# A change to a kernel

A Trainium2 kernel in raw Bass. Each change is traced through the code before it is run; then its result is given, and at the end why.

## The inputs

From the reference program:

~~~python
D_MODEL = 2048
BATCH = 1
SEQ = 256
DEPTH = 1
DEC_BATCH = 8
DEC_SEQ = 4
PAST_LEN = 256
PAGE_SIZE = 128
RW_HEADS = 16
RW_HEAD = 64
RW_WIDTH = RW_HEADS * RW_HEAD
D_DECAY_LORA = 96
D_AAA_LORA = 96
D_GATE_LORA = 128
RW_COLS = 3 * RW_WIDTH + D_DECAY_LORA + D_AAA_LORA + D_GATE_LORA
GN_EPS = 64e-5
ATT_HEADS = 8
KV_HEADS = 2
HEAD_DIM = 128
ATT_WIDTH = ATT_HEADS * HEAD_DIM
KV_WIDTH = KV_HEADS * HEAD_DIM
IDX_HEADS = 16
IDX_DIM = 64
IDX_W_SCALE = (IDX_HEADS * IDX_DIM) ** -0.5
TOPK_MAX = 256
Q_BLOCK = 128
ROPE_THETA = 10000.0
ATT_COLS = ATT_WIDTH + 2 * KV_WIDTH + IDX_HEADS * IDX_DIM + IDX_DIM + IDX_HEADS
GATE_COLS = 2 * D_MODEL
IN_COLS = RW_COLS + ATT_COLS + GATE_COLS
D_FF = 5632
CONV_W = 3
RMS_EPS = 1e-6
kernel_name = "rwkv7_dsa_gated_hybrid_step"
~~~

The reference program's inputs, by name, type and shape:

~~~text
x_prompt: float32 [1, 256, 2048]
x_sample: float32 [8, 4, 2048]
cache_k: float32 [1, 20, 128, 2, 128]
cache_v: float32 [1, 20, 128, 2, 128]
cache_kidx: float32 [1, 20, 128, 64]
state_wkv: float32 [1, 8, 16, 64, 64]
state_shift: float32 [1, 8, 3392]
state_conv: float32 [1, 8, 2, 5632]
page_table: int32 [8, 2]
norm1: float32 [1, 2048]
w_in: float32 [1, 2048, 10128]
rw_mu: float32 [1, 3392]
rw_w0: float32 [1, 1024]
rw_w2: float32 [1, 96, 1024]
rw_a0: float32 [1, 1024]
rw_a2: float32 [1, 96, 1024]
rw_g2: float32 [1, 128, 1024]
rw_k_k: float32 [1, 1024]
rw_k_a: float32 [1, 1024]
rw_r_k: float32 [1, 1024]
rw_lnx_w: float32 [1, 1024]
rw_lnx_b: float32 [1, 1024]
p_rw: float32 [1, 1024, 2048]
p_att: float32 [1, 1024, 2048]
w_o: float32 [1, 2048, 2048]
norm2: float32 [1, 2048]
w_up: float32 [1, 2048, 11264]
conv_w: float32 [1, 3, 5632]
conv_b: float32 [1, 5632]
w_down: float32 [1, 5632, 2048]
norm_f: float32 [2048]
~~~

## The kernel

This version passes the check below. Parts that the changes do not touch are left out, as marked.

~~~python
from contextlib import ExitStack
import numpy as np
import concourse.bass as bass
from concourse import mybir
F32 = mybir.dt.float32
F32R = mybir.dt.float32r
I32 = mybir.dt.int32
ALU = mybir.AluOpType
ACT = mybir.ActivationFunctionType
AX = mybir.AxisListType
P = 128
D_MODEL = 2048
SEQ = 256
DB, DS = 8, 4
NS = DB * DS
N = SEQ + NS
# ... lines 17 to 59 left out
def constants():
# ... lines 61 to 66 left out
    c["ident"] = eye
    c["mean_ones"] = np.full((P, P), 1.0 / D_MODEL)
    c["head_ones"] = blk(HD)
    c["tri_incl"] = (blk(CH) & upi) * (0.5 * DECAY_SCALE)
    c["tri_excl"] = (blk(CH) & up) * (0.5 * DECAY_SCALE)
# ... lines 72 to 87 left out
    at, o = {}, 0
    for k, v in c.items():
        at[k] = (o, v.shape[1])
# ... lines 91 to 106 left out
    for name, half in (("head", HDIM // 2), ("idx", ID // 2)):
# ... lines 108 to 131 left out
    return main, at, att, ata
# ... lines 133 to 139 left out
(PR_MUR, PR_MUK, PR_MUV, PR_A0H, PR_KK, PR_KA, PR_RK, PR_LW, PR_LB, NPRM) = range(10)
class Steps:
    def __init__(self, eng, sem):
        self.eng, self.sem, self.n, self.base = eng, sem, 0, 0
    def mark(self, ins):
        ins.then_inc(self.sem, 1)
        self.n += 1
    def sync(self):
        self.eng.wait_ge(self.sem, self.base + self.n)
    def done(self, ins):
        self.mark(ins)
        self.sync()
# ... lines 152 to 168 left out
def build(nc, a, o):
    start = (nc.sbuf_base + 31) // 32 * 32
    end = nc.sbuf_usable_end // 32 * 32
    def size_of(shape):
        return (4 * int(np.prod(shape[1:])) + 31) // 32 * 32
    def region(offset):
        def take(name, shape, dt=F32):
            t = nc.alloc_sbuf_tensor_at(name, shape, dt, offset=take.at)
            take.at += size_of(shape)
            assert take.at <= end, (name, take.at - end)
            return t
        take.at = offset
# ... lines 181 to 191 left out
    xn_at = m.at
    XN = m("x_split", [P, 2, KT, N], F32R)
    big = m.at
# ... lines 195 to 213 left out
    M8 = m("max8", [P, 8])
    ST8 = m("softmax_stats", [P, 16])
    QZ = m("q_grouped", [P, KVH, 4, AH, DS])
    sel_at = m.at
    ACC = m("scores", [P, 2, SEQ])
    ACS = m("scores_s", [NS, KEYS_S])
    RELU = m("relu", [P, 2, 2 * SEQ + 16])
    m = region(sel_at)
    PROB = m("prob", [P, 4 * SEQ])
    PRT = m("prob_t", [P, 2 * 4 * P])
    VTOK = m("v_tok", [P, 2, KVH * HDIM])
    m = region(big + (4 * (RW_T + 8) * E + 31) // 32 * 32)
    GATES = m("gates", [P, 2 * KT, N])
    r0 = m.at
# ... lines 228 to 237 stand in the diff
    r_end = m.at
    m = region(r0)
    PEXP = m("decay_exp", [P, 3, N])
    m = region(r0)
    U1 = m("u1", [P, 4, P])
    L1 = m("l1", [P, 4, P])
    U2 = m("u2", [P, 4, P])
    L2 = m("l2", [P, 4, P])
    TT = m("t_inv", [P, 4, P])
    ML = m("m_low", [P, 4, P])
    m = region(r0)
    UM = m("u_by_request", [NS, 2, DB * HD])
    VM = m("v_by_request", [NS, 2, DB * HD])
    m = region(r_end)
    AR = m("ar", [P, 2, 2, P])
    ARS = m("ar_s", [P, 2, NS])
    BT = m("b_t", [P, N])
    KTL = m("k_t", [P, N])
    TOK = m("tok", [P, 2, 3 * P])
    TOKS = m("tok_s", [NS, 3 * P])
    MB = m("mat_b", [P, 2, 2, 2 * P])
    MK = m("mat_k", [P, 2, 2, 2 * P])
# ... lines 260 to 265 stand in the diff
    MBS = m("mat_b_s", [NS, 2, 2 * NS])
    MKS = m("mat_k_s", [NS, 2, 2 * NS])
    MLS = m("m_low_s", [NS, 2, NS])
    TS = m("t_inv_s", [NS, 2, NS])
    L2S = m("l2_s", [NS, 2, NS])
    SPR = m("state_prod", [P, 2, NS])
    RS = m("rhs_s", [NS, P])
    US = m("u_s", [NS, P])
    PRM = m("pair_params", [P, NPRM])
# ... lines 275 to 281 stand in the diff
    HN = m("h_normed", [P, KT, N])
    m = region(r0)
    H = m("h", [P, KT, N])
    MG = m("merge_tmp", [P, 4, N])
    HSQ = m("h_squares", [P, 2, N])
    HRSTD = m("h_rstd", [P, N])
    m = region(big)
    XF = m("act_split", [P, 2, FT, N], F32R)
    CPREV = m("conv_prev", [P, FT, 2 * DB])
    COUT = m("conv_out", [P, FT, 2 + 2 * DB])
    GX = m("gate_ext", [P, 2, GE])
    CV = m("conv", [P, 2, 2, CE])
    m = region(xn_at)
    H2 = m("h2", [P, KT, N])
# ... lines 296 to 305 left out
    ident, mean_ones, head_ones = cst("ident"), cst("mean_ones"), cst("head_ones")
    tri_incl, tri_excl = cst("tri_incl"), cst("tri_excl")
# ... lines 308 to 310 left out
    tris_incl, tris_excl = small[:, 3 * NS:4 * NS], small[:, 4 * NS:5 * NS]
    ms_req = small[:, 5 * NS:5 * NS + DB]
    h_spill = nc.dram_tensor("h_spill", [P, KT * N], F32, kind="Internal").ap()
    with ExitStack() as ctx:
        BK = [ctx.enter_context(nc.psum_tensor(f"bank{i}", [P, 512], F32)) for i in range(8)]
        sems = {}
        def sem(name):
            if name not in sems:
                sems[name] = ctx.enter_context(nc.semaphore(name))
            return sems[name]
        block = ctx.enter_context(nc.Block())
        mm, tr = nc.tensor.matmul, nc.tensor.transpose
        actv = nc.scalar.activation
        V = nc.vector
# ... lines 325 to 380 left out
        def _(pe):
# ... lines 382 to 385 left out
            def blocks(n, slot, ks, out, rhs, first=True, last=True, k_from=0, split_from=None):
                for k in ks:
# ... lines 388 to 392 left out
                    ins = mm(out, w, hi, start=False, stop=last and k == ks[-1], skip_group_check=True)
# ... lines 394 to 409 left out
            def fill(count):
                while count and made[0] < FIRST_COLS * KT:
                    j, k = divmod(made[0], KT)
                    todo = min(count, KT - k)
                    n = FIRST_COLS + j
                    if k == 0:
                        pe.wait_ge(sem("w_split"), n + 1)
                        pe.wait_ge(sem("unit_out"), n - 1)
                    ins = blocks(n, j % 2, range(k, k + todo), BK[j % 2][:, 0:N], XN, k == 0, k + todo == KT)
                    if k + todo == KT:
                        ins.then_inc(sem("unit_done"), 1)
                    made[0] += todo
                    count -= todo
# ... lines 423 to 425 left out
            for i, t in enumerate(ROPE_TILES):
# ... lines 427 to 430 left out
                fill(FILL_ROPE)
            for qt in range(2):
                ins = tr(BK[4][:, qt * P:(qt + 1) * P], COLS[:, T_LW, 1 + qt * P:1 + (qt + 1) * P], ident)
# ... lines 434 to 457 left out
            fill(FILL_TOPK_S)
            for n in range(4, 20):
# ... lines 460 to 466 left out
                fill(FILL_DOTS)
            pe.wait_ge(sem("v_compact"), 1)
            pe.wait_ge(sem("relu"), 20)
            for kc in range(2):
                for g in range(KVH):
                    ins = tr(BK[4][:, (kc * KVH + g) * P:(kc * KVH + g + 1) * P], RT[:, g, kc * P:(kc + 1) * P], ident)
            ins.then_inc(sem("v_t"), 1)
            fill(FILL_TOPK)
            def sample_scores(half):
# ... lines 476 to 491 left out
                for b in range(4):
                    for g in range(KVH):
                        c0 = SEQ + DS * (4 * half + b)
                        i = b * KVH + g
                        ins = tr(BK[2 + i // 4][0:DS, i % 4 * P:(i % 4 + 1) * P], RT[:, g, c0:c0 + DS], ident)
                ins.then_inc(sem("v_new_t"), 1)
            def sample_step(n, half):
# ... lines 499 to 503 left out
                tr(BK[4][:, 0:P], PROB[:, 0:P], ident)
                tr(BK[4][:, P:2 * P], PROB[:, P:2 * P], ident)
                tr(BK[4][0:DS, 2 * P:3 * P], PROB[:, 2 * P:KEYS_S], ident).then_inc(sem("p_t"), 1)
                fill(FILL_P_T)
# ... lines 508 to 531 left out
            def prompt_step(n, g):
                pe.wait_ge(sem("prob"), n + 1)
                for kc in range(2):
                    for r in range(4):
                        ins = tr(BK[4 + kc][:, r * P:(r + 1) * P], PROB[:, r * SEQ + kc * P:r * SEQ + (kc + 1) * P], ident)
                ins.then_inc(sem("p_t"), 1)
                fill(FILL_P_T)
# ... lines 539 to 551 left out
            for n, (kind, which) in enumerate(ATT_STEPS):
                fill(FILL_SCORES)
                if n + 1 < len(ATT_STEPS):
                    scores(n + 1)
                fill(FILL_SOFTMAX)
                if kind == "sample":
                    sample_step(n, which)
                else:
                    prompt_step(n, which)
            fill(FIRST_COLS * KT)
            halves = [slice(0, 64), slice(64, 128)]
            def lora_za(v):
                pe.wait_ge(sem("lora_in"), v * 16)
                lw = COLS[:, T_LW]
                for tt in range(2):
                    mm(BK[2][:, tt * P:(tt + 1) * P], lw[0:97, tt * P:(tt + 1) * P], LORA[0:97, 0, :], start=True, stop=True)
                mm(BK[2][0:NS, 2 * P:3 * P], lw[0:97, SEQ:N], LORA[0:97, 0, :], start=True,
                   stop=True).then_inc(sem("z_mm"), 1)
                mm(BK[3][:, 0:N], LORA[0:LORA_A, 1, :], COLS[0:LORA_A, T_LA, 0:N], start=True,
                   stop=True).then_inc(sem("a_mm"), 1)
            def lora_g(v):
                mm(BK[6][:, 0:N], LORA[:, 2, :], COLS[:, T_LG, 0:N], start=True, stop=True).then_inc(sem("g_mm"), 1)
# ... lines 574 to 579 stand in the diff
                    while count:
                        j, k = divmod(pos[0], KT)
                        todo = min(count, KT - k)
                        n = it * 4 + (U_GATE + j)
                        if k == 0:
                            pe.wait_ge(sem("w_split"), n + 1)
                            pe.wait_ge(sem("unit_out"), n - 1)
                        ins = blocks(n, j % 2, range(k, k + todo), BK[j % 2][:, 0:N], XN, k == 0, k + todo == KT)
                        if k + todo == KT:
                            ins.then_inc(sem("unit_done"), 1)
# ... lines 590 to 606 stand in the diff
                        tr(BK[2 + tt][:, w * P:(w + 1) * P], src[:, tt * P:(tt + 1) * P], ident)
                    ins = tr(BK[7][0:NS, w * P:(w + 1) * P], src[:, SEQ:N], ident)
                ins.then_inc(sem("tok_mm"), 1)
                for tt in range(2):
                    for e, h in enumerate(halves):
                        ins = mm(BK[5 + e][:, tt * SEQ:(tt + 1) * SEQ], BT[h, tt * P:(tt + 1) * P],
                                 AR[h, tt].rearrange("p x n -> p (x n)"), start=True, stop=True)
                ins.then_inc(sem("b_mm"), 1)
                fill(4)
                pe.wait_ge(sem("bonus"), v)
                pe.wait_ge(sem("tok_sb"), v)
                def half_mm(e, h):
                    for tt in range(2):
                        mm(BK[4][:, (tt * 2 + e) * P:(tt * 2 + e + 1) * P], AR[h, tt, 0, :], BT[h, tt * P:(tt + 1) * P],
                           start=True, stop=True)
# ... lines 622 to 626 left out
                for tt in range(2):
                    for e, h in enumerate(halves):
                        mm(BK[2 + e][:, tt * SEQ:(tt + 1) * SEQ], KTL[h, tt * P:(tt + 1) * P],
                           AR[h, tt].rearrange("p x n -> p (x n)"), start=True, stop=True)
                pe.wait_ge(sem("head0_mm"), v)
                ins = half_mm(1, halves[1])
                ins.then_inc(sem("k_mm"), 1)
                fill(4)
                def four(bank, lhs, rhs):
                    for u in range(4):
                        ins = mm(BK[bank][:, u * P:(u + 1) * P], lhs[:, u], rhs[:, u], start=True, stop=True)
                    return ins
                settle(pe)
                pe.wait_ge(sem("block16"), v)
                four(5, L1, U1)
                four(6, U1, L1).then_inc(sem("inv_mm"), 1)
                pe.wait_ge(sem("mats"), v)
# ... lines 644 to 650 stand in the diff
                four(2, U2, L2)
                four(3, L2, TT).then_inc(sem("inv_mm"), 1)
                settle(pe)
                pe.wait_ge(sem("l2s"), v)
# ... lines 655 to 666 stand in the diff
                fill(3)
                for merge in range(2):
                    pe.wait_ge(sem("inv_l"), v * 8 - 4 + merge * 2)
                    if merge == 0:
                        b0 = 2, 3, 5
                    else:
                        b0 = 6, 4, 2
# ... lines 674 to 684 stand in the diff
                    if c:
                        pe.wait_ge(sem("state"), v * 5 - 4 + c)
                    mm(BK[5][r, 0:P], AR[:, tt, 0, r], STT[:], start=True, stop=False, skip_group_check=True)
                    for e in range(2):
                        ins = mm(BK[5][r, e * 64:e * 64 + 64], MK[:, tt, e, r], TOK[:, tt, 2 * P + e * 64:2 * P + e * 64 + 64],
                                 start=False, stop=True, skip_group_check=True)
                    ins.then_inc(sem("rhs_mm"), 1)
                    mm(BK[7][:, c * CH:(c + 1) * CH], STT[:], AR[:, tt, 1, r], start=True, stop=False, skip_group_check=True)
                    for e, h in enumerate(halves):
                        mm(BK[7][h, c * CH:(c + 1) * CH], TOK[:, tt, 2 * P + e * 64:2 * P + e * 64 + 64],
                           MK[:, tt, e, P + 64 * (c % 2):P + 64 * (c % 2) + 64], start=False, stop=False,
                           skip_group_check=True)
                def u_mm(c):
                    tt, r = c // 2, halves[c % 2]
                    settle(pe)
                    pe.wait_ge(sem(f"rhs{c}"), v)
                    for e in range(2):
                        ins = mm(BK[6][r, e * 64:e * 64 + 64], TT[r, tt * 2 + e, r], RR[r, e * 64:e * 64 + 64],
                                 start=True, stop=True)
                    ins.then_inc(sem("u_mm"), 1)
                def state_mm(c):
                    tt, r = c // 2, halves[c % 2]
                    pe.wait_ge(sem("u"), v * 4 - 3 + c)
                    mm(BK[4][:, 0:P], TOK[r, tt, 0:P], UU[r, :], start=True, stop=False)
                    mm(BK[4][:, 0:P], TOK[r, tt, P:2 * P], TOK[r, tt, 2 * P:3 * P], start=False, stop=True)
                    for e, h in enumerate(halves):
                        ins = mm(BK[7][h, c * CH:(c + 1) * CH], UU[r, e * 64:e * 64 + 64],
                                 MB[r, tt, e, P + 64 * (c % 2):P + 64 * (c % 2) + 64], start=False, stop=True,
                                 skip_group_check=True)
                    ins.then_inc(sem("state_mm"), 1)
                pe.wait_ge(sem("state"), v * 5 - 4)
# ... lines 716 to 721 left out
                        ins = mm(BK[3][h, b * 8:b * 8 + 8], SIN[h, b, :], ARS[h, :, b * DS:(b + 1) * DS], start=True, stop=True)
                ins.then_inc(sem("s0_mm"), 1)
                u_mm(0)
                fill(1)
                pe.wait_ge(sem("s0"), v)
                mm(BK[2][0:NS, 0:P], SPR[:, 0, :], ident, start=True, stop=False, skip_group_check=True)
                for e in range(2):
                    ins = mm(BK[2][0:NS, e * 64:e * 64 + 64], MKS[:, e, 0:NS], TOKS[:, 2 * P + e * 64:2 * P + e * 64 + 64],
                             start=False, stop=True, skip_group_check=True)
                ins.then_inc(sem("rhs_s_mm"), 1)
                state_mm(0)
                fill(1)
                rhs_mm(1)
                settle(pe)
                pe.wait_ge(sem("rhs_s"), v)
# ... lines 737 to 747 stand in the diff
                    mm(BK[2][h, :], TOKS[:, e * 64:e * 64 + 64], UM[:, e, :], start=True, stop=False)
                    ins = mm(BK[2][h, :], TOKS[:, P + e * 64:P + e * 64 + 64], VM[:, e, :], start=False, stop=True)
                ins.then_inc(sem("state_s_mm"), 1)
                u_mm(2)
                fill(1)
                state_mm(2)
                for e, h in enumerate(halves):
                    mm(BK[7][h, SEQ:N], US[:, e * 64:e * 64 + 64], MBS[:, e, NS:2 * NS], start=True, stop=False,
# ... lines 756 to 762 stand in the diff
                    pe.wait_ge(sem("state_s_done"), v)
                    lora_za(it + 2)
                fill(1)
                u_mm(3)
                fill(1)
                state_mm(3)
                if not last:
                    lora_g(it + 2)
                fill(3)
                pe.wait_ge(sem("y"), v)
                mm(BK[5][:, 0:N], head_ones, YS[:], start=True, stop=True).then_inc(sem("y_mean"), 1)
# ... lines 774 to 787 stand in the diff
            def p_units(g):
                for j in range(4):
                    n = g * 4 + (U_P + j)
                    pe.wait_ge(sem("w_split"), n + 1)
                    if not (isinstance(g, int) and j < 2):
                        pe.wait_ge(sem("p_out"), g * 4 + (j - 1))
                    b = 2 * (j % 2)
                    if isinstance(g, int) and j == 0:
                        pe.wait_ge(sem("o_split"), 1)
                    blocks(n, j % 2, range(8, 16), BK[b + 1][:, 0:N], XN)
                    if isinstance(g, int) and j == 0:
                        pe.wait_ge(sem("o_split"), 2)
                    blocks(n, j % 2, range(0, 8), BK[b][:, 0:N], XN).then_inc(sem("unit_done"), 1)
            pe.wait_ge(sem("unit_out"), U_P)
# ... lines 802 to 848 left out
        def _(act):
# ... lines 850 to 860 left out
            def norm_root(k, rstd):
                act.wait_ge(sem("norm_ms"), k + 1)
                actv(rstd[:], rstd[:], ACT.Sqrt).then_inc(sem("norm_rms"), 1)
# ... lines 864 to 938 left out
            for n, (kind, which) in enumerate(ATT_STEPS):
                if kind == "sample":
                    sample_values(n, which)
                    act.wait_ge(sem("s_max"), n + 1)
                    actv(PROB[:, 0:KEYS_S], BK[7][:, 0:KEYS_S], ACT.Exp, bias=ST8[:, 0:1], scale=HDIM ** -0.5,
                         accum_out=ST8[:, 4:5]).then_inc(sem("exp"), 1)
                else:
                    act.wait_ge(sem("s_max"), n + 1)
                    for r in range(4):
                        ins = actv(PROB[:, r * SEQ:(r + 1) * SEQ], PROB[:, r * SEQ:(r + 1) * SEQ], ACT.Exp,
# ... lines 949 to 975 left out
            actv(COLS[0:LORA_A, T_LA, 0:N], RKV[0:LORA_A, 1, :], ACT.Copy)
            actv(COLS[:, T_LG, 0:N], RKV[:, 2, :], ACT.Tanh, scale=0.5).then_inc(sem("lora_act"), 1)
            act.wait_ge(sem("att_out"), 4 * 16)
            def lora_out(v):
                act.wait_ge(sem("z_mm"), v)
                actv(LDT[:, 0:2, :].rearrange("p t f -> p (t f)"), BK[2][:, 0:2 * P], ACT.Tanh, scale=0.5)
                actv(LDT[0:NS, 2, :], BK[2][0:NS, 2 * P:3 * P], ACT.Tanh, scale=0.5).then_inc(sem("z_tanh"), 1)
                act.wait_ge(sem("a_mm"), v)
                if not (isinstance(v, int) and v == 1):
                    act.wait_ge(sem("u"), v * 4 - 4)
                act.wait_ge(sem("prm"), v)
                actv(AG[:], BK[3][:, 0:N], ACT.Tanh, bias=PRM[:, PR_A0H:PR_A0H + 1], scale=0.5).then_inc(sem("a_tanh"), 1)
            def kk_square(it, v):
                act.wait_ge(sem("rkv"), v)
# ... lines 990 to 998 stand in the diff
                    n = it * 4 + (U_GATE + j)
                    act.wait_ge(sem("unit_done"), n + 1)
# ... lines 1001 to 1045 stand in the diff
            act.wait_ge(sem("unit_done"), U_P)
            actv(XN[:, 0, 8:16, :], COLS[:, T_Q:T_Q + 8, 0:N], ACT.Copy).then_inc(sem("o_hi"), 1)
            act.wait_ge(sem("pair_done"), 1 + PAIRS)
            actv(XN[:, 0, 0:8, :], COLS[:, 0:8, 0:N], ACT.Copy).then_inc(sem("o_hi"), 1)
            act.wait_ge(sem("sout_done"), 16 * PAIRS)
            act.wait_ge(sem("stout_done"), 32 * PAIRS)
            act.dma_start(H[:], a["x"]).then_inc(sem("h_in"), 16)
            act.wait_ge(sem("o_split"), 2)
            xmv = XM[:].rearrange("p x (g j) n -> p x g j n", j=4)
            hv = H[:].rearrange("p (g j) n -> p g j n", j=4)
            def p_units(g):
                for j in range(4):
                    n = g * 4 + (U_P + j)
                    if isinstance(g, int):
                        dst = XM[:, 0, j, :]
# ... lines 1061 to 1065 left out
                    actv(dst, MG[:, 2 * (j % 2), :], ACT.Copy, scale=0.5).then_inc(sem("merge_hi"), 1)
# ... lines 1067 to 1131 left out
        def _(pool):
# ... lines 1133 to 1162 left out
            pool.memset(STT[:], 0.0).then_inc(sem("state"), 1)
            pool.dma_start(LORA[:], a["lora"][0]).then_inc(sem("lora_in"), 16)
            pool.dma_start(SIN[:], a["state_s"][0]).then_inc(sem("sin_in"), 16)
            def pair(it, last):
                v = it + 1
                n = it * 4 + U_GATE
                split_lo(pool, n + 2, 0)
                if not last:
                    pool.wait_ge(sem("g_mm"), v)
                    pool.dma_start(LORA[:], rows3(a["lora"][bass.ds(it + 1, 1)])).then_inc(sem("lora_in"), 16)
                split_lo(pool, n + 3, 1)
                split_lo(pool, n + 4, 0)
                pool.wait_ge(sem("state_s_done"), v)
                dst = a_or(o["wkv_s"], it)
                pool.dma_start(dst, SIN[:]).then_inc(sem("sout_done"), 16)
                pool.wait_ge(sem("state"), v * 5)
                for e, h in enumerate((slice(0, 64), slice(64, 128))):
                    pool.dma_start(a_or(o["wkv_p"], it)[h, :], STT[h, h]).then_inc(sem("stout_done"), 16)
                split_lo(pool, n + 5, 1)
                pool.wait_ge(sem("sout_done"), v * 16)
                if not last:
                    pool.dma_start(SIN[:], rows3(a["state_s"][bass.ds(it + 1, 1)])).then_inc(sem("sin_in"), 16)
                pool.wait_ge(sem("stout_done"), v * 32)
                if not last:
                    pool.tensor_tensor(STT[:], ident, ident, ALU.subtract).then_inc(sem("state"), 1)
# ... lines 1188 to 1194 left out
            with pool.Fori(0, PAIRS - 1) as it:
                pair(it, False)
            pair(PAIRS - 1, True)
        @block.vector
        def _(dve):
            st = Steps(dve, sem("dve_step"))
            dve.wait_ge(sem("norms_in"), 16)
            def norm(k, rstd, src, dst, gain, split):
# ... lines 1203 to 1205 left out
                st.done(V.reciprocal(rstd[:], rstd[:]))
# ... lines 1207 to 1232 left out
            for i, t in enumerate(ROPE_TILES):
                kind = "head" if t < T_V else "idx"
                dve.wait_ge(sem("rot"), i + 1)
                V.tensor_tensor(RT[:, 0, :], BK[2 + i % 2][:, 0:TE], acst("sin_" + kind), ALU.mult).then_inc(sem("rot_used"), 1)
                st.done(V.tensor_tensor(RT[:, 1, :], COLS[:, t, 1:E], acst("cos_" + kind), ALU.mult))
                dve.wait_ge(sem("rot_used"), i + 1)
                st.mark(V.tensor_tensor(COLS[:, t, 0:SEQ], RT[:, 0, 0:SEQ], RT[:, 1, 0:SEQ], ALU.add))
# ... lines 1240 to 1254 left out
            def select(scores, topk, bias, causal):
                m8 = M8[0:scores.shape[0], :]
                while topk > 0:
                    st.done(V.max(m8, scores))
                    if topk < 8:
                        st.done(V.memset(m8[:, topk:8], MARK))
                    st.done(V.match_replace(scores, m8, scores, MARK))
                    topk -= 8
                st.done(V.tensor_scalar(scores, scores, MARK / 2, -BIGNEG, ALU.is_lt, ALU.mult))
                return V.scalar_tensor_tensor(bias, scores, BIGNEG, causal, ALU.add, ALU.add)
            dve.wait_ge(sem("mixed"), 4)
            st.done(V.tensor_tensor(ACS[:], BK[6][0:NS, 0:KEYS_S], acst("causal_s", NS), ALU.add))
            st.done(select(ACS[:], TOPK_S, BIASS[:], acst("causal_s", NS)))
            dve.wait_ge(sem("wi_sb"), 1)
            for n in range(4, 20):
                qt, i = divmod(n - 4, 8)
                dve.wait_ge(sem("relu"), n + 1)
                for par in range(2):
# ... lines 1273 to 1276 left out
                    st.done(ins) if par == 0 else None
                ins.then_inc(sem("relu_used"), 1)
                dve.wait_ge(sem("relu_used"), n - 3)
            for qt in range(2):
                ins = select(ACC[:, qt, :], TOPK_P, BIASP[:, qt, :], acst("causal")[:, qt * SEQ:(qt + 1) * SEQ])
                if qt == 0:
                    st.done(ins)
# ... lines 1284 to 1292 left out
            for n, (kind, which) in enumerate(ATT_STEPS):
# ... lines 1294 to 1296 left out
                if kind == "sample":
                    st.done(V.tensor_reduce(ST8[:, 1:2], BK[7][:, 0:KEYS_S], AX.X, ALU.max, negate=True))
# ... lines 1299 to 1302 left out
                    st.done(V.reciprocal(ST8[:, 8:9], ST8[:, 4:5]))
# ... lines 1304 to 1313 left out
                st.done(V.reciprocal(ST8[:, 8:12], ST8[:, 4:8]))
# ... lines 1315 to 1329 left out
            def mix(src, dst, mu):
                st.done(mix_diff(src))
# ... lines 1332 to 1343 left out
            st.done(V.memset(COLS[LORA_W:LORA_W + 1, T_LW, 0:N], 1.0))
            st.done(V.tensor_scalar(COLS[:, T_LG, 0:N], COLS[:, T_LG, 0:N], 0.5, 0.5, ALU.mult, ALU.add))
            V.tensor_scalar(PRM_ALL[:, :, PR_A0H], PRM_ALL[:, :, PR_A0H], 0.5, None, ALU.mult).then_inc(sem("pair_done"), 1)
            dve.wait_ge(sem("pair_done"), 1)
            def params(it):
                V.tensor_copy(PRM[:], step(PRM_ALL[:, bass.ds(it, 1), :])).then_inc(sem("prm"), 1)
            def columns(it):
                return rwv[:, :, bass.ds(it, 1), :].rearrange("p j o e -> p (j o) e")
            def kk_max(v):
                dve.wait_ge(sem("kk_sum"), v)
                V.tensor_scalar(SQK[:], BK[4][:, 0:N], 1e-24, None, ALU.max).then_inc(sem("kk_max"), 1)
            def decay_and_a(v):
                dve.wait_ge(sem("z_tanh"), v)
                V.tensor_scalar(LDT[:, 0:2, :], LDT[:, 0:2, :], 1.0, None, ALU.add)
                V.tensor_scalar(LDT[0:NS, 2, :], LDT[0:NS, 2, :], 1.0, None, ALU.add).then_inc(sem("decay_tok"), 1)
# ... lines 1359 to 1370 stand in the diff
                st.done(V.reciprocal(SQK[:], SQK[:]))
                st.mark(V.scalar_tensor_tensor(KKN[:], k_, prm(PR_KK), SQK[:], ALU.mult, ALU.mult))
                st.done(V.tensor_scalar(KP[:], AG[:], 1.0, prm(PR_KA), ALU.subtract, ALU.mult))
                st.done(V.scalar_tensor_tensor(KP[:], KP[:], 1.0, k_, ALU.add, ALU.mult))
                V.scalar_tensor_tensor(SQK[:], r_, prm(PR_RK), KP[:], ALU.mult, ALU.mult).then_inc(sem("rkr"), 1)
                st.done(V.tensor_tensor(AG[:], KKN[:], AG[:], ALU.mult))
                dve.wait_ge(sem("decay"), v)
                def two(x):
                    return x[:, 0:SEQ].rearrange("p (t n) -> p t n", t=2)
                p, pi, px = PEXP[:, 0, :], PEXP[:, 1, :], PEXP[:, 2, :]
                V.scalar_tensor_tensor(AR[:, :, 0, :], two(KKN), -1.0, two(px), ALU.mult, ALU.mult)
                V.scalar_tensor_tensor(ARS[:, 0, :], KKN[:, SEQ:N], -1.0, px[:, SEQ:N], ALU.mult, ALU.mult)
                V.tensor_tensor(AR[:, :, 1, :], two(r_), two(p), ALU.mult)
                V.tensor_tensor(ARS[:, 1, :], r_[:, SEQ:N], p[:, SEQ:N], ALU.mult)
                V.tensor_tensor(BT[:], AG[:], pi, ALU.mult)
                V.tensor_copy(PC[:, 0:NCH], p[:, CH - 1:SEQ:CH])
                V.tensor_copy(PC[:, NCH:], p[:, SEQ + DS - 1:N:DS])
# ... lines 1388 to 1393 stand in the diff
                dve.wait_ge(sem("b_mm"), v)
                for e in range(2):
                    bank = BK[5 + e][:].rearrange("p (t f) -> p t f", t=2)
                    V.tensor_tensor(MB[:, :, e, :], bank, spread(m_ab, 1, [P, 2, 2 * P]), ALU.mult)
                    ins = V.tensor_tensor(U1[:, e::2, :], bank[:, :, 0:P], spread(m16u, 1, [P, 2, P]), ALU.mult)
                st.done(ins)
                V.tensor_tensor(TT[:], U1[:], spread(ident, 1, [P, 4, P]), ALU.add)
                dve.wait_ge(sem("k_mm"), v)
                bank = BK[4][:].rearrange("p (u f) -> p u f", u=4)
                V.tensor_tensor(L1[:], bank, spread(m16l, 1, [P, 4, P]), ALU.mult).then_inc(sem("block16"), 1)
                V.tensor_copy(ML[:], bank)
                for e in range(2):
                    bank = BK[2 + e][:].rearrange("p (t f) -> p t f", t=2)
                    V.tensor_tensor(MK[:, :, e, :], bank, spread(m_ab, 1, [P, 2, 2 * P]), ALU.mult)
                bank = BK[7][0:NS]
                st.mark(V.tensor_tensor(MBS[:], bank[:, 0:128].rearrange("p (e f) -> p e f", e=2), spread(ms_ab, 1, [NS, 2, 2 * NS]), ALU.mult))
                V.tensor_tensor(MKS[:], bank[:, 128:256].rearrange("p (e f) -> p e f", e=2), spread(ms_ab, 1, [NS, 2, 2 * NS]), ALU.mult)
                st.sync()
                V.tensor_tensor(TS[:], MBS[:, :, 0:NS], spread(ident[0:NS, 0:NS], 1, [NS, 2, NS]), ALU.add)
                V.tensor_tensor(MLS[:], bank[:, 256:320].rearrange("p (e f) -> p e f", e=2), spread(ms_l, 1, [NS, 2, NS]),
                                ALU.mult).then_inc(sem("mats"), 1)
                dve.wait_ge(sem("mats"), v)
                def grid(bank):
                    return BK[bank][:].rearrange("p (u f) -> p u f", u=4)
                def inv(k):
                    dve.wait_ge(sem("inv_mm"), v * 8 - 8 + k)
                def add_t(bank, k):
                    V.tensor_tensor(TT[:], TT[:], grid(bank), ALU.add).then_inc(sem("inv_l"), 1)
# ... lines 1422 to 1427 left out
                V.tensor_copy(L1[:], grid(2))
                add_t(3, 2)
                dve.wait_ge(sem("ts_mm"), v)
                V.tensor_tensor(TS[:], TS[:], BK[7][0:NS, 2 * NS:4 * NS].rearrange("p (e f) -> p e f", e=2),
                                ALU.add).then_inc(sem("ts"), 1)
                inv(3)
                V.tensor_tensor(U1[:], ML[:], spread(m32l, 1, [P, 4, P]), ALU.mult)
                add_t(6, 3)
                inv(4)
                add_t(4, 4)
                for merge in range(2):
                    inv(5 + 2 * merge)
                    V.tensor_copy(L2[:], grid((3, 4)[merge])).then_inc(sem("inv_l"), 1)
                    if merge == 0:
# ... lines 1442 to 1447 stand in the diff
                    r = halves[c % 2]
                    dve.wait_ge(sem("rhs_mm"), v * 4 - 3 + c)
                    V.tensor_copy(RR[r, :], BK[5][r, 0:P]).then_inc(sem(f"rhs{c}"), 1)
                    dve.wait_ge(sem("state"), v * 5 - 4 + c)
                    st.mark(V.tensor_scalar(STP[:], STT[:], PC[:, c:c + 1], None, ALU.mult))
                def u(c):
                    r = halves[c % 2]
                    dve.wait_ge(sem("u_mm"), v * 4 - 3 + c)
                    V.tensor_copy(UU[r, :], BK[6][r, 0:P]).then_inc(sem("u"), 1)
                def state(c):
                    st.sync()
                    dve.wait_ge(sem("state_mm"), v * 4 - 3 + c)
                    for h in halves:
                        ins = V.scalar_tensor_tensor(STT[h, h], BK[4][h, h], PC[h, c:c + 1], STP[h, h], ALU.mult, ALU.add)
                    ins.then_inc(sem("state"), 1)
# ... lines 1463 to 1466 left out
                state(0)
                rhs(1)
                dve.wait_ge(sem("u_s_mm"), v)
                st.done(V.tensor_copy(US[:], BK[3][0:NS, 0:P]))
                req = spread(ms_req, 2, [NS, DB, HD])
                for e in range(2):
                    for dst, val in ((UM, US[:, e * HD:(e + 1) * HD]), (VM, TOKS[:, 2 * P + e * HD:2 * P + (e + 1) * HD])):
                        ins = V.tensor_tensor(dst[:, e, :].rearrange("p (b f) -> p b f", b=DB), spread(val, 1, [NS, DB, HD]),
                                              req, ALU.mult)
                ins.then_inc(sem("u_s"), 1)
                u(1)
                state(1)
                rhs(2)
                u(2)
                dve.wait_ge(sem("state_s_mm"), v)
                st.done(V.tensor_tensor(SIN[:], SIN[:], BK[2][:].rearrange("p (b f) -> p b f", b=DB), ALU.add))
                V.tensor_tensor(SIN[:], SIN[:], spread(PC[:, NCH:], 2, [P, DB, HD]), ALU.mult).then_inc(sem("state_s_done"), 1)
                state(2)
                rhs(3)
                u(3)
                state(3)
                V.tensor_copy(YS[:, 0:SEQ], BK[7][:, 0:SEQ])
                dve.wait_ge(sem("s0"), v)
                V.tensor_tensor(YS[:, SEQ:N], BK[7][:, SEQ:N], SPR[:, 1, :], ALU.add).then_inc(sem("y"), 1)
                if not last:
                    st.mark(mix_diff(columns(it + 1)))
                dve.wait_ge(sem("y"), v)
                dve.wait_ge(sem("y_mean"), v)
                V.scalar_tensor_tensor(YS[:], BK[5][:, 0:N], -1.0 / HD, YS[:], ALU.mult, ALU.add).then_inc(sem("y_centred"), 1)
                if not last:
                    st.sync()
                    dve.wait_ge(sem("prm"), it + 2)
                    mix_add(columns(it + 1), RKV, PRM).then_inc(sem("rkv"), 1)
                dve.wait_ge(sem("y_var"), v)
                V.tensor_scalar(YQ[:], BK[5][:, 0:N], 1.0 / HD, GN_EPS, ALU.mult, ALU.add).then_inc(sem("y_var_sb"), 1)
# ... lines 1502 to 1507 stand in the diff
                st.done(V.tensor_scalar(YS[:], YS[:], PRM_LN[:, 0:1], PRM_LN[:, 1:2], ALU.mult, ALU.add))
                st.done(V.tensor_tensor(YS[:], YS[:], step(rwv[:, 1, bass.ds(it, 1), 0:N]), ALU.add))
                dve.wait_ge(sem("g_sb"), v)
                V.tensor_tensor(step(rwv[:, 0, bass.ds(it, 1), 0:N]), YS[:], step(rwv[:, 2, bass.ds(it, 1), 0:N]),
                                ALU.mult).then_inc(sem("pair_done"), 1)
            params(0)
            dve.wait_ge(sem("prm"), 1)
# ... lines 1515 to 1520 stand in the diff
            for i, (x, t) in enumerate(((8, T_Q), (0, 0))):
                dve.wait_ge(sem("o_hi"), i + 1)
                V.tensor_tensor(XN[:, 1, x:x + 8, :], COLS[:, t:t + 8, 0:N], XN[:, 0, x:x + 8, :].bitcast(F32),
                                ALU.subtract).then_inc(sem("o_split"), 1)
            dve.wait_ge(sem("w_split"), U_P + 2)
            xmv = XM[:].rearrange("p x (g j) n -> p x g j n", j=4)
            hv = H[:].rearrange("p (g j) n -> p g j n", j=4)
            def p_units(g):
                for j in range(4):
                    n = g * 4 + (U_P + j)
                    m1 = g * 4 + (j + 1)
                    b, s0 = 2 * (j % 2), 2 * (j % 2)
                    if isinstance(g, int):
                        ga, gb, hi, lo = GATES[:, j, :], GATES[:, KT + j, :], XM[:, 0, j, :], XM[:, 1, j, :]
# ... lines 1535 to 1571 left out
            def up_pair(g, j):
# ... lines 1573 to 1581 left out
                st.done(V.tensor_copy(hist[:, :, 0:2], prev.rearrange("p (b f) -> p b f", f=2)))
                dve.wait_ge(sem("gate_out"), p1)
                c = CV[:, j, 0, :]
                st.done(V.tensor_scalar(c, gx[:, 0:CE], cf[:, 0:1], cf[:, 3:4], ALU.mult, ALU.add))
                st.done(V.scalar_tensor_tensor(c, gx[:, 1:1 + CE], cf[:, 1:2], c, ALU.mult, ALU.add))
# ... lines 1587 to 1702 left out
~~~

## The check

Each version is built for the chip and then run in the instruction-level simulator with its race detector on. The run must end, and the outputs must be finite and agree with the reference within bounds. A version can fail by a data race, a semaphore race, a deadlock, NaN or inf, wrong values, a read of memory that it has not written, or a refusal by the build. The simulator fills memory that was never written with NaN and refuses most reads of bytes that still belong to an earlier tile.

## Change 1, to the kernel above

~~~diff
--- before.py
+++ after.py
@@ -228,10 +228,8 @@
     m = region(r0)
     DIFF = m("diff", [P, 3, TE])
     RKV = m("rkv", [P, 3, N])
-    YS = nc.alloc_sbuf_tensor_at("y", [P, N], F32, offset=m.at)
     KKN = m("kk_unit", [P, N])
     AG = m("a_gate", [P, N])
-    YQ = nc.alloc_sbuf_tensor_at("y_sq", [P, N], F32, offset=m.at)
     KP = m("k_mixed", [P, N])
     SQK = m("squares_k", [P, N])
     LDT = m("decay_tok", [P, 3, P])
@@ -260,6 +258,7 @@
     LORA = m("lora", [P, 3, P])
     SIN = m("state_s", [P, DB, HD])
     STT = m("state", [P, P])
+    YS = nc.alloc_sbuf_tensor_at("y", [P, N], F32, offset=m.at)
     STP = m("state_decayed", [P, P])
     RR = m("rhs", [P, P])
     UU = m("u", [P, P])
@@ -275,7 +274,7 @@
     PRM_LN = m("pair_params_ln", [P, 2])
     ROOT = m("root_table", [P, 1])
     PC = m("chunk_decay", [P, NCH + DB])
-    print("SPARE", end - m.at)
+    YQ = m("y_sq", [P, N])
     m = region(big)
     XM = m("merged_split", [P, 2, KT, N], F32R)
     m = region(big)
@@ -574,6 +573,17 @@
             def kk_sum(v):
                 pe.wait_ge(sem("kk_sq"), v)
                 mm(BK[4][:, 0:N], head_ones, SQK[:], start=True, stop=True).then_inc(sem("kk_sum"), 1)
+            def log_decay(v):
+                pe.wait_ge(sem("decay_tok"), v)
+                pe.wait_ge(sem("g_sb"), v)
+                for bank, tri, tris in ((5, tri_incl, tris_incl), (6, tri_excl, tris_excl)):
+                    for tt in range(2):
+                        mm(BK[bank][:, tt * P:(tt + 1) * P], LDT[:, tt, :], tri, start=True, stop=True)
+                    ins = mm(BK[bank][:, SEQ:N], LDT[0:NS, 2, :], tris, start=True, stop=True)
+                ins.then_inc(sem("log_decay"), 1)
+            def bonus_mm(v):
+                pe.wait_ge(sem("rkr"), v)
+                mm(BK[4][:, 0:N], head_ones, SQK[:], start=True, stop=True).then_inc(sem("bonus_mm"), 1)
             def pair(it, last=False):
                 pos = [0]
                 def fill(count):
@@ -590,17 +600,7 @@
                         pos[0] += todo
                         count -= todo
                 v = it + 1
-                fill(6)
-                pe.wait_ge(sem("decay_tok"), v)
-                pe.wait_ge(sem("g_sb"), v)
-                for bank, tri, tris in ((5, tri_incl, tris_incl), (6, tri_excl, tris_excl)):
-                    for tt in range(2):
-                        mm(BK[bank][:, tt * P:(tt + 1) * P], LDT[:, tt, :], tri, start=True, stop=True)
-                    ins = mm(BK[bank][:, SEQ:N], LDT[0:NS, 2, :], tris, start=True, stop=True)
-                ins.then_inc(sem("log_decay"), 1)
-                fill(6)
-                pe.wait_ge(sem("rkr"), v)
-                mm(BK[4][:, 0:N], head_ones, SQK[:], start=True, stop=True).then_inc(sem("bonus_mm"), 1)
+                fill(2)
                 pe.wait_ge(sem("ar_ready"), v)
                 for w, src in enumerate((BT, KTL, RKV[:, 2, :])):
                     for tt in range(2):
@@ -644,7 +644,7 @@
                 for e in range(2):
                     ins = mm(BK[7][0:NS, e * 32:e * 32 + 32], MBS[:, e, 0:NS], MLS[:, e, :], start=True, stop=True)
                 ins.then_inc(sem("l2s_mm"), 1)
-                fill(4)
+                fill(3)
                 pe.wait_ge(sem("inv_u"), v * 5 - 4)
                 pe.wait_ge(sem("inv_l"), v * 8 - 7)
                 four(4, L2, U2)
@@ -655,12 +655,12 @@
                 for e in range(2):
                     ins = mm(BK[7][0:NS, 64 + e * 32:96 + e * 32], L2S[:, e, :], TS[:, e, :], start=True, stop=True)
                 ins.then_inc(sem("ts_mm"), 1)
-                fill(4)
+                fill(2)
                 pe.wait_ge(sem("inv_u"), v * 5 - 3)
                 pe.wait_ge(sem("inv_l"), v * 8 - 6)
                 four(5, U1, L1)
                 four(6, L1, TT).then_inc(sem("inv_mm"), 1)
-                fill(4)
+                fill(3)
                 pe.wait_ge(sem("inv_u"), v * 5 - 2)
                 pe.wait_ge(sem("inv_l"), v * 8 - 5)
                 four(4, L2, TT).then_inc(sem("inv_mm"), 1)
@@ -674,11 +674,11 @@
                     for u in range(4):
                         tr(BK[b0[0]][:, u * P:(u + 1) * P], TT[:, u], ident)
                     four(b0[1], U1, TT).then_inc(sem("inv_mm"), 1)
-                    fill(3)
+                    fill(2)
                     pe.wait_ge(sem("inv_u"), v * 5 - 1 + merge)
                     pe.wait_ge(sem("inv_l"), v * 8 - 3 + merge * 2)
                     four(b0[2], L1, L2).then_inc(sem("inv_mm"), 1)
-                    fill(3)
+                    fill(2)
                 pe.wait_ge(sem("inv_l"), v * 8)
                 def rhs_mm(c):
                     tt, r = c // 2, halves[c % 2]
@@ -737,11 +737,11 @@
                 for e in range(2):
                     ins = mm(BK[3][0:NS, e * 64:e * 64 + 64], TS[:, e, :], RS[:, e * 64:e * 64 + 64], start=True, stop=True)
                 ins.then_inc(sem("u_s_mm"), 1)
-                fill(1)
+                fill(2)
                 u_mm(1)
-                fill(1)
+                fill(2)
                 state_mm(1)
-                fill(1)
+                fill(3)
                 rhs_mm(2)
                 pe.wait_ge(sem("u_s"), v)
                 for e, h in enumerate(halves):
@@ -756,7 +756,7 @@
                        skip_group_check=True)
                     mm(BK[7][h, SEQ:N], TOKS[:, 2 * P + e * 64:2 * P + e * 64 + 64], MKS[:, e, NS:2 * NS], start=False,
                        stop=True, skip_group_check=True)
-                fill(1)
+                fill(2)
                 rhs_mm(3)
                 if not last:
                     settle(pe)
@@ -774,14 +774,22 @@
                 fill(4)
                 pe.wait_ge(sem("y_sq"), v)
                 mm(BK[5][:, 0:N], head_ones, YQ[:], start=True, stop=True).then_inc(sem("y_var"), 1)
-                fill(1)
+                fill(4)
                 if not last:
                     kk_sum(it + 2)
+                fill(2)
+                if not last:
+                    log_decay(it + 2)
+                fill(6)
+                if not last:
+                    bonus_mm(it + 2)
                 fill(KT * 4 - pos[0])
             pe.wait_ge(sem("pair_done"), 1)
             lora_za(1)
             lora_g(1)
             kk_sum(1)
+            log_decay(1)
+            bonus_mm(1)
             with pe.Fori(0, PAIRS - 1) as it:
                 pair(it)
             pair(PAIRS - 1, last=True)
@@ -990,9 +998,14 @@
                 actv(SQK[:], RKV[:, 1, :], ACT.Square, scale=PRM[:, PR_KK:PR_KK + 1]).then_inc(sem("kk_sq"), 1)
                 act.wait_ge(sem("g_mm"), v)
                 actv(step(rwv[:, 2, bass.ds(it, 1), 0:N]), BK[6][:, 0:N], ACT.Copy).then_inc(sem("g_sb"), 1)
-            def kk_root(v):
+            def kk_root_and_decays(v):
                 act.wait_ge(sem("kk_max"), v)
                 actv(SQK[:], SQK[:], ACT.Sqrt).then_inc(sem("kk_norm"), 1)
+                actv(ROOT[:], ident[:, 0:1], ACT.Exp)
+                act.wait_ge(sem("log_decay"), v)
+                actv(PEXP[:, 0, :], BK[5][:, 0:N], ACT.Exp)
+                actv(PEXP[:, 1, :], BK[5][:, 0:N], ACT.Exp, scale=-1.0)
+                actv(PEXP[:, 2, :], BK[6][:, 0:N], ACT.Exp).then_inc(sem("decay"), 1)
             def pair(it, last=False):
                 v = it + 1
                 def stream(j):
@@ -1001,45 +1014,41 @@
                     actv(step(gatesv[:, bass.ds(it, 1), j, :]), BK[j % 2][:, 0:N], ACT.Tanh,
                          scale=0.5).then_inc(sem("unit_out"), 1)
                     split_hi(act, n + 2, j % 2)
-                act.wait_ge(sem("log_decay"), v)
-                actv(PEXP[:, 0, :], BK[5][:, 0:N], ACT.Exp)
-                actv(PEXP[:, 1, :], BK[5][:, 0:N], ACT.Exp, scale=-1.0)
-                actv(PEXP[:, 2, :], BK[6][:, 0:N], ACT.Exp).then_inc(sem("decay"), 1)
                 act.wait_ge(sem("tok_mm"), v)
                 actv(TOK[:, 0, :], BK[2][:, 0:3 * P], ACT.Copy)
                 actv(TOK[:, 1, :], BK[3][:, 0:3 * P], ACT.Copy)
                 actv(TOKS[:], BK[7][0:NS, 0:3 * P], ACT.Copy).then_inc(sem("tok_sb"), 1)
-                stream(0)
                 def evac(dst, bank, k):
                     act.wait_ge(sem("inv_mm"), v * 8 - 8 + k)
                     actv(dst[:].rearrange("p u f -> p (u f)"), BK[bank][:], ACT.Copy).then_inc(sem("inv_u"), 1)
                 evac(U2, 5, 1)
                 evac(U1, 4, 2)
                 evac(L2, 5, 3)
-                stream(1)
+                stream(0)
                 evac(L1, 2, 5)
                 evac(L1, 6, 7)
-                stream(2)
                 act.wait_ge(sem("s0_mm"), v)
                 for x in range(2):
                     src = BK[3][:, 0:DB * 2 * DS].rearrange("p (b x t) -> p x b t", b=DB, x=2)[:, x]
                     ins = actv(by_request(SPR[:, x, :]), src, ACT.Copy)
                 ins.then_inc(sem("s0"), 1)
+                stream(1)
                 if not last:
                     lora_out(it + 2)
                 act.wait_ge(sem("y_centred"), v)
                 actv(YQ[:], YS[:], ACT.Square).then_inc(sem("y_sq"), 1)
+                stream(2)
                 if not last:
                     kk_square(it + 1, it + 2)
                 actv(ROOT[:], ident[:, 0:1], ACT.Sqrt)
                 act.wait_ge(sem("y_var_sb"), v)
                 actv(YQ[:], YQ[:], ACT.Sqrt).then_inc(sem("y_std"), 1)
                 if not last:
-                    kk_root(it + 2)
+                    kk_root_and_decays(it + 2)
                 stream(3)
             lora_out(1)
             kk_square(0, 1)
-            kk_root(1)
+            kk_root_and_decays(1)
             with act.Fori(0, PAIRS - 1) as it:
                 pair(it)
             pair(PAIRS - 1, last=True)
@@ -1359,12 +1368,10 @@
                 dve.wait_ge(sem("a_tanh"), v)
                 V.tensor_scalar(AG[:], AG[:], 0.5, 0.5, ALU.mult, ALU.add).then_inc(sem("a_sb"), 1)
             halves = [slice(0, 64), slice(64, 128)]
-            def pair(it, last=False):
-                v = it + 1
+            def head(it, v):
                 r_, k_, v_ = RKV[:, 0, :], RKV[:, 1, :], RKV[:, 2, :]
                 def prm(i):
                     return PRM[:, i:i + 1]
-                st.mark(V.tensor_copy(PRM_LN[:], PRM[:, PR_LW:PR_LB + 1]))
                 dve.wait_ge(sem("rkv"), v)
                 dve.wait_ge(sem("a_sb"), v)
                 dve.wait_ge(sem("kk_norm"), v)
@@ -1388,6 +1395,8 @@
                 V.tensor_tensor(KTL[:], KP[:], pi, ALU.mult).then_inc(sem("ar_ready"), 1)
                 dve.wait_ge(sem("bonus_mm"), v)
                 V.tensor_tensor(step(rwv[:, 1, bass.ds(it, 1), 0:N]), BK[4][:, 0:N], v_, ALU.mult).then_inc(sem("bonus"), 1)
+            def pair(it, last=False):
+                v = it + 1
                 dve.wait_ge(sem("tok_mm"), v)
                 dve.wait_ge(sem("ar_ready"), v)
                 dve.wait_ge(sem("bonus"), v)
@@ -1442,6 +1451,7 @@
                         V.tensor_tensor(U1[:], ML[:], spread(m64l, 1, [P, 4, P]), ALU.mult)
                     inv(6 + 2 * merge)
                     add_t((5, 2)[merge], 6 + 2 * merge)
+                st.done(V.tensor_copy(PRM_LN[:], PRM[:, PR_LW:PR_LB + 1]))
                 if not last:
                     params(it + 1)
                 def rhs(c):
@@ -1502,6 +1512,7 @@
                 if not last:
                     kk_max(it + 2)
                     decay_and_a(it + 2)
+                    head(it + 1, it + 2)
                 dve.wait_ge(sem("y_std"), v)
                 st.done(V.reciprocal(YQ[:], YQ[:]))
                 st.done(V.tensor_tensor(YS[:], YS[:], YQ[:], ALU.mult))
@@ -1515,6 +1526,7 @@
             mix(columns(0), RKV, PRM).then_inc(sem("rkv"), 1)
             kk_max(1)
             decay_and_a(1)
+            head(0, 1)
             st.repeat(PAIRS - 1, PAIR_STEPS, pair)
             pair(PAIRS - 1, last=True)
             dve.wait_ge(sem("pair_done"), 1 + PAIRS)
~~~

### Trace

1. Inventory.
- Layout: YS moves onto the offset of STP/RR/UU. YQ gets private space at the tail. The SPARE print goes.
- PE: `log_decay` (BK5/BK6) and `bonus_mm` (BK4) leave the start of `pair` and run at its end for `it + 2`, plus once in the prologue. Fill counts change.
- ACT: the three decay Exps join `kk_root`. The streams move later.
- DVE: the first part of `pair` becomes `head(it, v)`, called as `head(0, 1)` and as `head(it + 1, it + 2)`. The PRM_LN copy moves to just before `params(it + 1)`.

2. Fill arithmetic. The old printed fills are 6+6+4+4+4+4+4+3 and four of 3, giving 47, then nine of 1 and 3+4+1, giving 64 = 4·KT.
The new ones are 2+4+4+3+2+3+3+8 = 29. The chain adds 1+1+2+2+3+1+2+1+1 = 14, for 43. Then 3, 4, 4, 2 and 6 give 62. The closing `fill(KT * 4 - pos[0])` is 2, so the count never goes negative.

3. Can the stream moves deadlock? Unit j starts at 16j and needs `unit_out >= n-1` and `w_split >= n+1`, hence stream(j-2).
- Unit 1 starts in the fill 15→18 and needs the previous stream(3), which ACT finishes before `tok_mm`.
- stream(0) sits after `evac(L2, 5, 3)`. Unit 0 ends in that same fill, which PE issues after inv_mm 3 and before it waits for the next ACT result.
- Unit 2 starts in the fill 31→33 and needs stream(0), already reached. Unit 1 ends there too. stream(1) follows `s0`, and `s0` needs nothing from that fill.
- Unit 3 starts in the fill 46→50 and needs stream(1) and Pool's split of n+3. The only wait written out in Pool's `pair` ahead of that split is `g_mm` v, from the previous pair.
- stream(2) follows y_sq. Unit 2 ends at 48, before PE waits for y_sq.
- The next unit 0 needs stream(2) and Pool's n+4 split, which precedes Pool's `state_s_done` wait. No cycle appears.

4. Cycle at the pair's tail? PE: y_var, kk_sum, log_decay, bonus_mm. ACT: y_sq, stream(2), kk_sq, y_std, kk_norm, Exps, stream(3). DVE: y_var_sb, kk_max, decay_tok, a_sb, head.
kk_sum needs kk_sq, which needs rkv, given before the y_var wait. log_decay needs decay_tok (before head) and g_sb. The Exps need log_decay. head needs kk_norm, then decay, then bonus_mm, which needs rkr from before the `decay` wait. Every edge points forward. The prologue has the same order with v=1.

5. Byte map from r0. RKV and the other N-wide tiles use N=288. With TE taken as 296 (its definition is left out): DIFF 0–3552, RKV to 7008, KKN to 8160, AG to 9312, KP to 10464, SQK to 11616, LDT to 13152. Overlays: PEXP 0–3456; U1, L1, U2, L2, TT, ML are 2048 each, to 12288; UM/VM 0–8192.
Does the early PEXP hit DIFF? The Exps wait on log_decay, hence decay_tok, issued by DVE after `mix_add(...)` read DIFF. PE has finished UM/VM by `state_s_mm`, which DVE waited for.
Does AG hit TT while u_mm(3) reads it? `act.wait_ge(sem("u"), v * 4 - 4)` with v=it+2 demands four u's of this pair, so TT is finished.
KKN and KP are written after that. ML's last printed reader is the DVE m64l multiply, well before SQK and LDT are rewritten.

6. Do head's results survive into the next pair? BT, KTL, AR, RKV[:,2] and ARS lie outside what the rest of pair `it` writes. In the next pair U1/TT are written after `b_mm`, and L1/ML after `k_mm`, by which time the PE transposes have read RKV. The old AR/BT/KTL readers are PE matmuls ahead of state_mm(3), which DVE waited for; the Trainium skill states that matmuls complete in program order. PC's old readers, rhs(c), state(c) and the SIN scaling, precede head on DVE, with many waits between.

7. PSUM. log_decay writes BK5 after DVE read y_var out of it, since decay_tok comes later on that queue. BK6 is guarded by the g_sb wait. bonus_mm overwrites BK4 after rkr, later than kk_max. In the next pair, BK5/BK6 are written after `ar_ready`, hence after the Exps. BK4 is written after `pe.wait_ge(sem("bonus"), v)`. BK2/BK3 were drained by z_tanh and a_tanh, on which ar_ready depends. BK7 was read before `y`.

8. Parameters. Does head use the right PRM? `params(it + 1)` ran earlier in the pair, and the `prm` wait at it+2 precedes mix_add. PRM_LN takes pair it's values with `st.done` before PRM is overwritten, and the final YS scaling reads PRM_LN. ACT's last reads of the old PRM ended before kk_norm of the previous round.
The bonus product overwrites rwv[:,1,it+1] after mix_add consumed those columns. After that the current pair reads only index `it`.

9. Step counter. Each looped pair still holds one PRM_LN mark plus one set of head marks, so the count given to `st.repeat` is unchanged. Head's prologue marks come before the repeat; its body is left out.

10. YS on STP (0–512), RR (512–1024), and UU's first 128 bytes. YS is first written by `V.tensor_copy(YS[:, 0:SEQ], ...)` after state(3). That waited for state_mm 4v, so PE is done with UU, and u_mm(3) is done with RR.
STP is read by the immediately preceding DVE instruction with no wait between. Is that write-after-read exposed? The instructions share one strict FIFO queue. The skill's measured same-engine hazard is a read after a write; here the reader is first and the output trails its input through the pipeline. It does not state the reverse case outright, so some doubt remains.
From there until pair_done nothing writes STP, RR or UU; head does not touch them. In the next pair rhs(0) writes RR only after many waits, and the PE and ACT readers of YS finished before y_var.

11. YQ. ACT's square waits for y_centred, later on DVE than the last YQ read. Growth is 1152 bytes; the total cannot be formed because some allocations are left out. The allocator asserts the limit.

12. ROOT's extra Exp writes a scratch column no printed line reads. The Exps read PSUM in fp32, which is legal for ScalarE. The later H load waits on pair_done, sout_done and stout_done, so the moved YS is dead by then.

13. Weighing: every moved wait travelled with its block, and the tail chain has no cycle. The riskiest access is YS written over STP right after state(3) reads it; FIFO order, together with the state_mm wait for the PE readers, closes it. The forecast is a pass, with small risks in that adjacency and the unseen space total.

Verdict before the run: it passes the check (chance of passing: 77 in 100).

### Result

The version failed with a data race.

~~~text
RaceCondition: Single-core race (core 0)
WRITE(y_113) without proper synchronization with prior op READ(state_decayed_114) which is DVE instruction #383, but this WRITE is only synchronized with DVE instructions through #382.
Prior Instruction I-7926 : DVE TensorScalarPtr wait:S[state_mm]>=R[DVE_tmp_7849] out=[dt.float32@state_112_set:[[128, 64], [1, 64]]] in=[dt.float32@bank4_set:[[512, 64], [1, 64]], dt.float32@chunk_decay_128_set+3:[[12, 64], [1, 1]], dt.float32@state_decayed_114_set:[[128, 64], [1, 64]]] op0=AluOpType.mult reverse0=False op1=AluOpType.add reverse1=False apply_transpose=False is_tensor_scalar_addr=False is_scalar_tensor_tensor=True is_tensor_tensor_scan=False negate_second_output=False 
Current Instruction I-7928 : DVE TensorCopy out=[dt.float32@y_113_set:[[288, 128], [1, 256]]] in=[dt.float32@bank7_set:[[512, 128], [1, 256]]] 
~~~

## Trying a fix

The message names the `TensorCopy` into y_113, I-7928, writing over state_decayed_114, which `state(3)` reads in I-7926, DVE #383. DVE is synchronized only through #382. Placing `YS` at `STP`'s offset set this off; steps 10 and 13 saw the adjacency but trusted FIFO order. The `state_mm` wait covers PE readers, not this DVE read. A repair that leaves `YS` there has to wait for `state(3)` to complete: `state` then counts 1 + 4 + 5(v-1) = 5v. Waiting there keeps the new layout. The same slip stands in `kk_root_and_decays`: its Exp writes `ROOT` after the pair's Sqrt wrote it, and neither `y_var_sb` nor `kk_max` implies that Sqrt completed. `kk_norm`, raised by a later ACT instruction, does.

~~~diff
--- before.py
+++ after.py
@@ -1002,4 +1002,5 @@
                 act.wait_ge(sem("kk_max"), v)
                 actv(SQK[:], SQK[:], ACT.Sqrt).then_inc(sem("kk_norm"), 1)
+                act.wait_ge(sem("kk_norm"), v)
                 actv(ROOT[:], ident[:, 0:1], ACT.Exp)
                 act.wait_ge(sem("log_decay"), v)
@@ -1496,4 +1497,5 @@
                 u(3)
                 state(3)
+                dve.wait_ge(sem("state"), v * 5)
                 V.tensor_copy(YS[:, 0:SEQ], BK[7][:, 0:SEQ])
                 dve.wait_ge(sem("s0"), v)
~~~

The `state` wait covers both half updates before `YS` overwrites `STP`. Pool's next increment follows its own wait for 5v, so it is ordered after the counted increments. The `kk_norm` wait counts one increment per round, already issued by ACT, so neither wait can close a cycle. No allocation changes. The remaining risk is a hidden ordering fault among the moved blocks or in left-out lines; a pass is more likely than not. Chance of passing: 80 in 100.

The patched version passed the check.

The patched version passed, so the `state` wait removes the reported race, and with both waits in place no further fault appeared; it was not run on a chip. The whole change stays. Given up is the overlap of the `YS` copy with the end of `state(3)`. The `kk_norm` wait also holds the Exp into `ROOT` behind the Sqrt of `SQK`. No message named `ROOT` and no run tested that wait alone, so its need is unproven.

## Why change 1 failed

The deciding rule is the message's: a write over bytes that an earlier instruction of the same DVE queue read needs a wait or an explicit drain that covers that read.

On a chip the case is open: VectorE is strict FIFO, and the Trainium skill measures only the same-engine read-after-write as unsafe. Harm was not run.

In the passing kernel `YS` sat on `KKN`, so this copy never touched `STP`.

The trace in hindsight. Step 10 found the exact pair and asked the right question, then closed it with "The instructions share one strict FIFO queue." That assumes that issue order satisfies the race detector for a write after a read. Step 13 turned the admitted doubt into closure.

The printed code showed the needed discipline. The change itself writes `st.done(V.tensor_copy(PRM_LN[:], PRM[:, PR_LW:PR_LB + 1]))` directly before `params(it + 1)` overwrites `PRM`, a same-queue write after read that step 8 even cites. `rhs(c)` likewise waits on `state` before rewriting `STP`. No counterpart stood before the `YS` copy until the patched version.

Step 12 looked for readers of `ROOT` and left out its earlier writer on the same queue. Whether the check would object to that pair was not shown. The trace named no second fault.

To carry over. When an SBUF buffer that compute instructions write is moved onto another's bytes in raw Bass, list the last readers and writers of the old bytes on every engine, the new writer's own included, and require for each a wait or an explicit drain that covers its completion, directly or through a later instruction ordered after it; VectorE queue order does not satisfy the race detector for a write after a read.
